# A change to a kernel

A Trainium2 kernel in raw Bass. Each change is traced through the code before it is run; then its result is given, and at the end why.

## The inputs

From the reference program:

~~~python
D_MODEL = 1024
BATCH = 1
SEQ = 128
DEPTH = 1
DEC_BATCH = 1
DEC_SEQ = 512
PAST_LEN = 256
GRID_W = 64
N_HEADS = 8
KV_HEADS = 2
Q_PER_KV = N_HEADS // KV_HEADS
HEAD_DIM = 64
ATTN_WIDTH = N_HEADS * HEAD_DIM
KV_WIDTH = KV_HEADS * HEAD_DIM
Q_BLOCK = 128
ROPE_THETA = 10000.0
ROPE_PAIRS = HEAD_DIM // 4
R_HEADS = 8
R_HEAD_DIM = 64
R_WIDTH = R_HEADS * R_HEAD_DIM
DECAY_RANK = 64
ICLR_RANK = 64
GATE_RANK = 128
R_IN_WIDTH = 3 * R_WIDTH + DECAY_RANK + ICLR_RANK + GATE_RANK
IN_WIDTH = ATTN_WIDTH + 2 * KV_WIDTH + R_IN_WIDTH + 2 * D_MODEL
D_FF = 2816
N_MOD = 6
NORM_EPS = 1e-6
GN_EPS = 64e-5
DECAY_OFFSET = 0.5
kernel_name = "hybrid_dit_attn_rwkv7_prefix_step"
~~~

The reference program's inputs, by name, type and shape:

~~~text
x_prompt: float32 [1, 128, 1024]
x_sample: float32 [1, 512, 1024]
cache_k: float32 [1, 1, 2, 256, 64]
cache_v: float32 [1, 1, 2, 256, 64]
state_rwkv: float32 [1, 1, 2, 8, 64, 64]
c: float32 [1, 1024]
c_ctx: float32 [1024]
w_ada: float32 [1, 1024, 6144]
b_ada: float32 [1, 6144]
norm1_g: float32 [1, 1024]
w_in: float32 [1, 1024, 4608]
q_norm_g: float32 [1, 64]
k_norm_g: float32 [1, 64]
rwkv_conv: float32 [1, 3, 1792]
rwkv_w0: float32 [1, 2, 512]
rwkv_w2: float32 [1, 2, 64, 512]
rwkv_a0: float32 [1, 2, 512]
rwkv_a2: float32 [1, 2, 64, 512]
rwkv_g2: float32 [1, 128, 512]
rwkv_k_k: float32 [1, 512]
rwkv_k_a: float32 [1, 512]
rwkv_r_k: float32 [1, 8, 64]
rwkv_ln_g: float32 [1, 512]
rwkv_ln_b: float32 [1, 512]
w_attn_br: float32 [1, 512, 1024]
w_rwkv_br: float32 [1, 512, 1024]
w_out: float32 [1, 1024, 1024]
norm2_g: float32 [1, 1024]
ffn_up: float32 [1, 1024, 5632]
ffn_conv: float32 [1, 3, 5632]
ffn_down: float32 [1, 2816, 1024]
final_norm_g: float32 [1024]
~~~

## The kernel

This version passes the check below. Parts that the changes do not touch are left out, as marked.

~~~python
from contextlib import ExitStack
import numpy as np
import concourse.bass as bass
from concourse import mybir
ALU = mybir.AluOpType
ACT = mybir.ActivationFunctionType
F32 = mybir.dt.float32
F32R = mybir.dt.float32r
AX = mybir.AxisListType.X
ds = bass.ds
P = 128
D = 1024
KD = D // P
T = 640
LAT, CTX = 512, 128
TP = 644
L0, C0 = 1, 514
HALF = TP // 2
FLAT = 512 - HALF
NT = T // P
NU = 14
FF = 22
NBLK_U, NBLK_Q, NBLK_G = 7, 3, 8
BLK_BR = NBLK_U + NBLK_Q + NBLK_G
BLK_OUT = BLK_BR + 4
BLK_UP = BLK_OUT + 4
NBLK = BLK_UP + FF
WEL = KD * 256
LEVELS = (2, 4, 8, 16, 32, 64)
# ... lines 30 to 35 stand in the diff
                    ("rconv", NU * 3), ("fconv", 2 * FF * 3), ("w0", 8), ("a0", 8), ("kk", 4), ("ka", 4),
                    ("rk", 4), ("lng", 4), ("lnb", 4)):
        at[name] = n
        n += w
    return at, n
def const_columns():
    at, n = {}, 0
    for name, w in (("ident", P), ("ones", P), ("blk", P), ("rot", P), ("sii", P), ("mar", 4 * P),
                    ("m1t", 2 * P), ("lev", len(LEVELS) * 2 * P), ("reset", T), ("cos", LAT), ("sin", LAT)):
        at[name] = n
        n += w
    return at, n
def constants():
    at, n = const_columns()
# ... lines 50 to 70 left out
    lev = []
# ... lines 72 to 87 left out
        self.eng, self.sem, self.base, self.n = eng, sem, 0, 0
# ... lines 89 to 94 left out
    def last(self, ins):
        self.need(self.do(ins))
    def enter(self, i, per):
        self.before, self.per = self.n + 0, per
# ... lines 99 to 103 left out
def build(nc, io):
# ... lines 105 to 107 left out
    par_d, con_d, x_d, wada_d, wblk_d, wdn_d = (io[k] for k in ("par", "con", "x", "wada", "wblk", "wdn"))
# ... lines 109 to 112 left out
    br_s = nc.dram_tensor("branch_scratch", [8, P, TP], F32, kind="Internal").ap()
    ctx = ExitStack()
    ctx.enter_context(nc.allow_non_contiguous_dma(reason="small layouts"))
    spot = [16512]
    top = 229344
    def sb(name, shape, dt=F32):
        n = 4 * int(np.prod(shape[1:]))
        t = nc.alloc_sbuf_tensor_at(name, shape, dt, offset=spot[0])
        spot[0] += (n + 31) // 32 * 32
        assert spot[0] <= top, (name, spot[0])
        return t
    def sem(name):
        return ctx.enter_context(nc.semaphore(name))
    ps = ctx.enter_context(nc.psum_tensor("ps", [P, 8, 512], F32))
    psf = ps[:, :, :].rearrange("p b n -> p (b n)")
    def bank(b, n=512, off=0):
        return psf[:, b * 512 + off:b * 512 + off + n]
    par = sb("par", [P, npar])
    con = sb("con", [P, ncon])
    onesr = sb("onesr", [P, P], F32R)
    modT = sb("modT", [P, 48, 2])
    sc1g = sb("sc1g", [P, KD, 2])
    sc2g = sb("sc2g", [P, KD, 2])
    g1h = sb("g1h", [P, KD, 2])
    g2h = sb("g2h", [P, KD, 2])
    silu_c = sb("silu_c", [P, KD, 2])
# ... lines 139 to 142 left out
    raw = [sb(f"raw{s}", [P, WEL]) for s in range(2)]
# ... lines 144 to 150 left out
    hf = [sb(f"hf{s}", [P, TP]) for s in range(2)]
    rs = sb("rs", [P, TP])
    xr = sqf
    norm_end = spot[0]
    hhi = [sb(f"hhi{k}", [P, TP], F32R) for k in range(KD)]
# ... lines 156 to 162 stand in the diff
    spot[0] = top - 4 * (6 * TP + 2 * T)
    qkv = sb("qkv", [P, 6, TP])
    keep_u = spot[0]
    wdad = sb("wdad", [P, T])
    gdT = sb("gdT", [P, T])
    spot[0] = h_end
# ... lines 169 to 173 left out
    spot[0] = common
# ... lines 175 to 180 left out
    arn = [sb(f"arn{s}", [P, TP]) for s in range(2)]
    rt1 = sb("rt1", [P, LAT])
# ... lines 183 to 188 stand in the diff
    prc = sb("prc", [P, 2, 4, P])
    ptc = sb("ptc", [P, 2, 4, P])
    aT = sb("aT", [P, 4, TP])
    assert spot[0] <= top - 4 * (6 * TP + 2 * T)
    spot[0] = common
# ... lines 194 to 203 left out
    after_kt, spot[0] = spot[0], kt_at
    rwo = [sb(f"rwo{s}", [P, TP]) for s in range(2)]
    spot[0] = after_kt
    ksum = [sb(f"ksum{s}", [P, T]) for s in range(2)]
    ecin = [sb(f"ecin{s}", [P, 3, 2, NT]) for s in range(2)]
    ecol = [sb(f"ecol{s}", [P, 3, 2, NT]) for s in range(2)]
# ... lines 210 to 215 stand in the diff
        abm.append(sb(f"abm{s}", [P, 2, 2, 2, P]))
        tm.append(sb(f"tm{s}", [P, 2, 2, P]))
        rm.append(sb(f"rm{s}", [P, 2, 2, P]))
        hm.append(sb(f"hm{s}", [P, 2, 2, P]))
        xa.append(sb(f"xa{s}", [P, 2, 4, 64]))
        bkt.append(sb(f"bkt{s}", [P, 2, 2, P]))
        slot_end = spot[0]
# ... lines 223 to 228 stand in the diff
    mn = [sb(f"mn{s}", [P, NT, 4, 64]) for s in range(2)]
    assert spot[0] <= keep_u, (spot[0], keep_u)
    spot[0] = temps_at
    tb = [sb(f"tb{j}", [P, T]) for j in range(11)]
    assert spot[0] <= keep_u, (spot[0], keep_u)
# ... lines 234 to 240 stand in the diff
    mhi = [sb(f"mhi{k}", [P, TP], F32R) for k in range(KD)]
    mlo = [sb(f"mlo{k}", [P, TP], F32R) for k in range(KD)]
    spot[0] = norm_end
    x1 = sb("x1", [P, KD, TP])
    x1_end = spot[0]
    h2hi = [sb(f"h2hi{k}", [P, TP], F32R) for k in range(KD)]
    h2lo = [sb(f"h2lo{k}", [P, TP], F32R) for k in range(KD)]
    af = sb("af", [P, FF, TP - 2])
    spot[0] = after_ring
# ... lines 250 to 255 left out
    spot[0] = x1_end
# ... lines 257 to 261 left out
    ident, blk1, rotm, ones = cc("ident"), cc("blk"), cc("rot"), cc("ones")
    sii = cc("sii").rearrange("p (h n) -> p h n", h=2)
    mar = cc("mar", 4 * P).rearrange("p (d a n) -> p d a n", d=2, a=2)
    m1t = cc("m1t", 2 * P).rearrange("p (d n) -> p d n", d=2)
    lev = cc("lev", len(LEVELS) * 2 * P).rearrange("p (l d n) -> p l d n", l=len(LEVELS), d=2)
    reset, cosT, sinT = cc("reset", T), cc("cos", LAT), cc("sin", LAT)
    def pc(name, i=0, n=1):
        return par[:, ds(PC[name] + i, n)]
    def halves(ap, n=TP):
        return ap[:, 0:HALF], ap[:, HALF:n]
    def out_halves(b, n=TP):
        at = b * 512 + FLAT
# ... lines 274 to 278 left out
    par_ld, con_ld, x_ld = sem("par_loaded"), sem("constants_loaded"), sem("x_loaded")
    ada_ld = [sem(f"ada_loaded{s}") for s in range(2)]
    w_ld = [sem(f"weights_loaded{s}") for s in range(2)]
    hi_done, lo_done = sem("weights_hi_split"), sem("weights_lo_split")
# ... lines 283 to 288 stand in the diff
    mod_done, setup_done = sem("mod_ready"), sem("derived_ready")
    dve, act = sem("vector_steps"), sem("scalar_steps")
    barrier = sem("phase_over")
# ... lines 292 to 294 left out
    cache_ld = sem("cache_loaded")
# ... lines 296 to 302 stand in the diff
    rw_ld = [sem(f"rwkv_loaded{s}") for s in range(2)]
# ... lines 304 to 311 left out
    dv_e = [sem(f"epilogue_vector{s}") for s in range(2)]
# ... lines 313 to 319 stand in the diff
    x1_ld = sem("x_again_loaded")
# ... lines 321 to 325 left out
    def phase_over(eng, n):
        eng.drain().then_inc(barrier, 1)
        eng.wait_ge(barrier, 4 * n)
# ... lines 329 to 333 left out
        return (it * NT + t) * len(names) + names.index(name) + 1
# ... lines 335 to 351 stand in the diff
                sp.dma_start(raw[s][:, :], wblk_d[2 * i + s]).then_inc(w_ld[s], 16)
        for s in range(2):
            sp.wait_ge(hi_done, NBLK - 1 + s)
            sp.wait_ge(lo_done, NBLK - 1 + s)
            sp.dma_start(raw[s][:, 0:512], wdn_d[s]).then_inc(wd_ld[s], 16)
        with sp.Fori(1, FF) as i:
            for s in range(2):
                sp.wait_ge(d_hi, 2 * i + s - 1)
                sp.wait_ge(d_lo, 2 * i + s - 1)
                sp.dma_start(raw[s][:, 0:512], wdn_d[2 * i + s]).then_inc(wd_ld[s], 16)
        for k in range(KD):
            sp.wait_ge(yo_done, k + 1)
            sp.dma_start(y_d[k], yout[k % 2][:, :]).then_inc(y_st[k % 2], 16)
        for s in range(2):
            sp.wait_ge(y_st[s], 16 * KD // 2)
    @block.gpsimd
    def _(gp):
# ... lines 369 to 389 left out
        gp.wait_ge(kv_st, 32)
        gp.wait_ge(a_st, 16)
        phase_over(gp, 3)
        for i in range(2):
            for s in range(2):
                for j in range(3):
                    gp.dma_start(uc[s][:, j, :], u_s[2 * i + s + 4 * j]).then_inc(rw_ld[s], 16)
                gp.dma_start(wcur[s][:, :, :], wlow_d[2 * i + s]).then_inc(rw_ld[s], 16)
                gp.dma_start(gcur[s][:, :], g2_d[2 * i + s]).then_inc(rw_ld[s], 16)
                gp.dma_start(stv[s][:, :, :], st_d[2 * i + s]).then_inc(rw_ld[s], 16)
            for s in range(2):
                gp.wait_ge(dv_s, 10 * i + s + 1)
                gp.dma_start(ns_d[2 * i + s], stf[s][:, :, :]).then_inc(ns_st, 16)
            for s in range(2):
                gp.wait_ge(rwo_done, 2 * i + s + 1)
                gp.dma_start(br_s[2 * i + s + 4], rwo[s][:, :]).then_inc(rw_st, 16)
            gp.wait_ge(ns_st, 32 * i + 32)
# ... lines 407 to 415 stand in the diff
            gp.dma_start(gld[f % 2][:, :, :], gate_s[f]).then_inc(gl_ld[f % 2], 16)
        gp.wait_ge(tile_done, 2 * BLK_OUT)
        gp.wait_ge(mf_done, KD)
        gp.wait_ge(m_lo, KD)
        gp.dma_start(x1[:, :, :], x_d).then_inc(x1_ld, 16)
        phase_over(gp, 5)
    @block.tensor
    def _(pe):
        def sum_squares(n):
            outs = out_halves(4)
            for k in range(KD):
                pe.wait_ge(sqs_done, n * KD + k + 1)
                for j, part in enumerate((sqh[k % 2], sql[k % 2])):
                    for o, x in zip(outs, halves(part)):
                        mm = pe.matmul(o, onesr[:, :], x, start=(k == 0 and j == 0), stop=(k == KD - 1 and j == 1))
                mm.then_inc(sq_used, 1)
        def dense_tile(s, j, ks, xh, xl, outs, width, stop=True):
            for n, k in enumerate(ks):
                hi = whi[s][:, k * width + j * P:k * width + j * P + P]
                lo = wlo[s][:, k * width + j * P:k * width + j * P + P]
                first, last = n == 0, n == len(ks) - 1
                for w, x in ((hi, xl[n]), (lo, xh[n]), (hi, xh[n])):
                    for o, v in zip(outs, halves(x)):
                        mm = pe.matmul(o, w, v, start=first, stop=last and w is hi and x is xh[n])
                    first = False
            return mm
        def dense_block(b, s, xh, xl):
            for j in range(2):
                if j == 0:
                    pe.wait_ge(lo_done, b + 1)
# ... lines 446 to 466 stand in the diff
            for s in range(2):
                dense_block(2 * i + s, s, hhi, hlo)
# ... lines 469 to 474 left out
        for j in range(5):
            at = 1024 * (j % 2)
# ... lines 477 to 480 left out
            pe.matmul(psf[:, at + 512:at + TP], blk1, asq[j % 2][:, 512:TP], start=True, stop=True).then_inc(ass_done, 1)
# ... lines 482 to 491 left out
        def scores(n):
            h, qt = n // 4, n % 4
# ... lines 494 to 498 left out
            for part in range(2):
                mm = pe.matmul(bank(2 * (n % 2) + 1, 256), q, kst[:, part, h // 4, 512:768], start=part == 0, stop=part == 1)
            mm.then_inc(s_done, 1)
        scores(0)
        for n in range(32):
            h, qt = n // 4, n % 4
            if n < 31:
                scores(n + 1)
# ... lines 507 to 517 stand in the diff
                for c in range(6):
                    mm = pe.matmul(bank(6 + h % 2)[rows], vt[:, c, 64 * (h // 4):64 * (h // 4) + 64],
                                   pt[h % 2][:, c, :], start=(c == 0), stop=(c == 5))
                mm.then_inc(o_done, 1)
        pe.wait_ge(exp_done, 32)
        for g in range(2):
            for j in range(4):
                h = 4 * g + j
                rows = slice(64 * (h % 2), 64 * (h % 2) + 64)
                mm = pe.matmul(bank(2 * g + j % 2, P, P * (j // 2)), qkv[rows, h // 2, C0:C0 + CTX], k2c[rows, g, :],
                               start=True, stop=True)
            mm.then_inc(s_done, 1)
        for g in range(2):
            pe.wait_ge(prob_done, 33 + g)
            for j in range(4):
                mm = pe.transpose(bank(4 + g, P, P * j), prc[:, g, j, :], ident)
            mm.then_inc(pt_done, 1)
# ... lines 535 to 537 left out
            for j in range(4):
                h = 4 * g + j
                rows = slice(64 * (h % 2), 64 * (h % 2) + 64)
                mm = pe.matmul(bank(6 + g, P, P * (j // 2))[rows], vt[:, 6, 64 * g:64 * g + 64], ptc[:, g, j, :],
                               start=True, stop=True)
            mm.then_inc(o_done, 1)
        phase_over(pe, 3)
        def chunk_stage(it, t, s, name):
# ... lines 546 to 550 left out
                pe.wait_ge(ac_g[s], at_stage(AC_ST, it, tt, n))
            if name == "KAB":
                if t == 0:
                    pe.wait_ge(dv_prep, 10 * it + 10)
                else:
                    dv("QY", t - 1)
                    ac("MN", t - 1)
                for n, src in enumerate((kt[s], bt[s])):
                    for d in range(2):
                        for h in range(2):
                            mm = pe.matmul(bank(b + 2 * n + h, 256, 256 * d), src[:, d, tok], ar[s][:, d, t, h, :, :],
                                           start=True, stop=True)
            elif name == "TR":
# ... lines 564 to 569 left out
                for d in range(2):
                    for n, src in enumerate((bt[s], kt[s])):
                        mm = pe.transpose(bank(b + 2, P, P * (2 * d + n)), src[:, d, tok], ident)
# ... lines 573 to 611 left out
            elif name == "MN":
                for d in range(2):
                    for h in range(2):
                        o = bank(b + 2, P, P * (2 * d + h))
                        pe.matmul(o, wu[s][:, d, 2 * h:2 * h + 2, :], bkt[s][:, d, 0, :], start=True, stop=False)
                        mm = pe.matmul(o, vz[s][:, 2 * h:2 * h + 2, :], bkt[s][:, d, 1, :], start=False, stop=True)
            mm.then_inc(pe_g[s], 1)
        pe.wait_ge(low_done, 1)
        with pe.Fori(0, 2) as it:
            for s in range(2):
                pe.wait_ge(rw_ld[s], 96 * it + 96)
                for j in range(5):
                    n = 5 * s + j
                    at = 1024 * (n % 2)
# ... lines 626 to 629 left out
                    else:
                        d, low = (j - 1) // 2, (j - 1) % 2
                        rows = slice(64 * low, 64 * low + 64)
# ... lines 633 to 638 stand in the diff
                        chunk_stage(it, t, s, name)
            for s in range(2):
                pe.wait_ge(ac_g[s], at_stage(AC_ST, it, NT - 1, "MN"))
                pe.wait_ge(dv_g[s], at_stage(DV_ST, it, NT - 1, "QY"))
                for d in range(2):
                    for h in range(2):
                        mm = pe.matmul(bank(4 * s + 3, 64, 64 * d)[64 * h:64 * h + 64], mn[s][:, 4, 2 * d + h, :],
                                       si[s][:, 4, d, h, :], start=True, stop=True)
                mm.then_inc(pe_s, 1)
            for j in range(3):
                for s in range(2):
                    pe.wait_ge(dv_s, 10 * it + 2 + 2 * j + s + 1)
                    for d in range(2):
                        t = j if d == 0 else 3 - j
                        for h in range(2):
                            mm = pe.matmul(bank(4 * s, 64, 64 * d)[64 * h:64 * h + 64], mn[s][:, t, 2 * d + h, :],
# ... lines 655 to 730 left out
    def _(ac):
        st = Steps(ac, act)
        def squares(n, src):
            for k in range(KD):
# ... lines 735 to 739 left out
                    ac.wait_ge(d_evac, k + 1)
# ... lines 741 to 750 stand in the diff
                    ac.wait_ge(h_done, n * KD + k - 1)
                for c, (a, w) in enumerate(((L0, LAT), (C0, CTX))):
# ... lines 753 to 758 stand in the diff
            ac.wait_ge(tile_done, 2 * b - 2)
            ac.wait_ge(w_ld[s], 8 * (b - s) + 16)
            split_hi(b, s)
        ac.wait_ge(par_ld, 16)
# ... lines 763 to 774 stand in the diff
            ac.wait_ge(w_ld[s], 16)
            split_hi(s, s)
        def conv_evac(n, j, wcol, fr, fa, conv_k):
# ... lines 778 to 781 left out
            ac.activation(fa[j][:, :], tile(2 * j), ACT.Identity, scale=wcol).then_inc(tile_evac, 1)
# ... lines 783 to 796 left out
        for b in range(NBLK_U + NBLK_Q, BLK_BR):
            if b + 1 < BLK_BR:
                next_hi(b + 1, (b + 1) % 2)
            for j in range(2):
# ... lines 801 to 804 left out
                ac.activation(gout[j][:, :], tile(2 * j), ACT.Tanh, scale=0.5).then_inc(tile_evac, 1)
        phase_over(ac, 2)
        for j in range(5):
# ... lines 808 to 813 left out
            at = 1024 * (j % 2)
            st.last(ac.activation(arn[j % 2][:, :], psf[:, at:at + TP], ACT.Ln, scale=1.0 / 64, bias=EPS))
            ac.activation(arn[j % 2][:, :], arn[j % 2][:, :], ACT.Exp, scale=-0.5).then_inc(arn_done, 1)
        ac.wait_ge(vt_done, 1)
        ac.activation(vt[:, 0:4, :], bank(6).rearrange("p (t n) -> p t n", t=4), ACT.Copy)
        ac.activation(vt[:, 6, :], bank(7, P), ACT.Copy).then_inc(vt_copied, 1)
        def head_out(h):
# ... lines 821 to 834 stand in the diff
            for j in range(4):
# ... lines 836 to 839 left out
        for g in range(2):
            ac.wait_ge(o_done, 9 + g)
# ... lines 842 to 847 stand in the diff
        with ac.Fori(0, 2) as it:
            for s in range(2):
# ... lines 850 to 853 left out
                ac.activation(tb[0][:, :], uk, ACT.Square, scale=pc("kk", 2 * it + s)).then_inc(ac_prep, 1)
                ac.wait_ge(pe_prep, 10 * it + 5 * s + 1)
                at = 1024 * (5 * s % 2)
                ac.activation(tb[1][:, :], psf[:, at:at + T], ACT.Ln, bias=1e-12).then_inc(prep_read, 1)
                ac.wait_ge(prep_read, 10 * it + 5 * s + 3)
                ac.activation(tb[1][:, :], tb[1][:, :], ACT.Exp, scale=-0.5).then_inc(ac_prep, 1)
                for d in range(2):
                    if d == 1:
                        ac.wait_ge(dv_prep, 10 * it + 5 * s + 3)
                    for j, (dst, bias) in enumerate(((tb[3], hw0), (tb[4], ha0))):
                        n = 1 + 2 * d + j
                        at = 1024 * ((5 * s + n) % 2)
                        ac.wait_ge(pe_prep, 10 * it + 5 * s + n + 1)
                        ac.activation(dst[:, :], psf[:, at:at + T], ACT.Tanh, scale=0.5,
# ... lines 868 to 877 stand in the diff
                        b = 4 * s
                        ac.wait_ge(pe_g[s], at_stage(PE_ST, it, t, name))
                        if name == "TR":
                            src = bank(b + 1, 2 * P).rearrange("p (d h n) -> p d h n", d=2, h=2)
                            for d in range(2):
                                ac.activation(xa[s][:, d, 0:4:3, :], src[:, d], ACT.Copy)
# ... lines 884 to 896 left out
            for s in range(2):
                at = (4 * s + 2) * 512
                ac.wait_ge(pe_e[s], 5 * it + 1)
                ac.activation(ep[s][0][:, :], psf[:, at:at + T], ACT.Copy).then_inc(ac_e[s], 1)
# ... lines 901 to 903 left out
            for s in range(2):
                at = (4 * s + 2) * 512
                ac.wait_ge(pe_e[s], 5 * it + 3)
                ac.activation(ep[s][2][:, :], psf[:, at:at + T], ACT.Ln, scale=1.0 / 64, bias=GN_EPS).then_inc(ln_done, 1)
                ac.wait_ge(ln_done, 2 * it + s + 1)
                ac.activation(ep[s][2][:, :], ep[s][2][:, :], ACT.Exp, scale=-0.5).then_inc(ac_e[s], 1)
# ... lines 910 to 921 stand in the diff
                if b < BLK_UP:
                    next_hi(b, b % 2)
            ac.wait_ge(mf_done, f + 1)
            ac.activation(mhi[f][:, :], m1[f % 2][:, :], ACT.Copy).then_inc(m_hi, 1)
        for b in range(BLK_OUT + 2, BLK_UP):
# ... lines 927 to 935 stand in the diff
            if split:
                next_hi(b + 2, s)
            ac.wait_ge(conv_done, 2 * j0 + NU + 2)
            ac.activation(ftg[:, :], fcg[:, :], ACT.Tanh, scale=0.5).then_inc(tg_done, 1)
        for j0 in range(2):
            up_block(BLK_UP + j0, j0, j0 % 2, j0 == 0, True)
# ... lines 942 to 946 left out
        def down_hi(n, s, k, first):
# ... lines 948 to 951 left out
            ac.activation(dhi[s][:, :], af[:, k, :], ACT.Copy).then_inc(d_hi, 1)
# ... lines 953 to 962 left out
    def _(dv):
        st = Steps(dv, dve)
        TT, STT, TS = dv.tensor_tensor, dv.scalar_tensor_tensor, dv.tensor_scalar
        def split_squares(n):
            for k in range(KD):
# ... lines 968 to 971 left out
                TT(sql[k % 2][:, :], sqf[k % 2][:, :], sqh[k % 2][:, :].bitcast(F32), ALU.subtract).then_inc(sqs_done, 1)
        def modulate(n, src, hi, lo):
            dv.wait_ge(rs_done, n + 1)
            for k in range(KD + 1):
                if k < KD:
                    if k >= 2:
# ... lines 978 to 985 stand in the diff
            TT(wlo[s][:, :], raw[s][:, :], whi[s][:, :].bitcast(F32), ALU.subtract).then_inc(lo_done, 1)
# ... lines 987 to 994 stand in the diff
        st.last(STT(sc, sc, 1.0, cin, ALU.add, ALU.mult))
        TS(sc, sc, 0.5, None, ALU.mult).then_inc(silu_done, 1)
        TS(hw0[:, :, :].rearrange("p k c -> p (k c)"), pc("w0", 0, 8), 0.5, None, ALU.mult)
        TS(ha0[:, :, :].rearrange("p k c -> p (k c)"), pc("a0", 0, 8), 0.5, None, ALU.mult)
        TS(kac[:, 0, :], pc("ka", 0, 4), 0.5, None, ALU.mult)
        TS(kac[:, 1, :], pc("ka", 0, 4), -0.5, 1.0, ALU.mult, ALU.add)
        TS(qg8[:, :], pc("qg"), 0.125, None, ALU.mult)
# ... lines 1002 to 1014 stand in the diff
        next_lo(1, 1)
        def convolve(n, j, taps, fr, fa, outs):
            dv.wait_ge(tile_evac, n + 3)
            st.last(STT(fa[j][:, 1:TP - 1], fr[j][:, 0:TP - 2], taps(0), fa[j][:, 1:TP - 1], ALU.mult, ALU.add))
# ... lines 1019 to 1021 left out
        def u_tile(n, j, dst, wait_stored):
# ... lines 1023 to 1047 left out
        for j in range(5):
# ... lines 1049 to 1071 left out
            else:
# ... lines 1073 to 1082 left out
                ins.then_inc(qst_done, 1)
        def score_max(n):
            dv.wait_ge(s_done, n + 1)
            dv.tensor_reduce(nmax[:, n:n + 1], psf[:, 1024 * (n % 2):1024 * (n % 2) + 768], AX, ALU.max, negate=True)\
                .then_inc(max_done, 1)
        score_max(0)
        for n in range(32):
# ... lines 1090 to 1102 stand in the diff
            for r in range(2):
                ins = dv.tensor_reduce(nmax[:, 32 + 4 * g + r:36 + 4 * g:2], bank(2 * g + r, 2 * P).rearrange("p (h n) -> p h n", h=2),
                                       AX, ALU.max, negate=True)
            ins.then_inc(max_done, 1)
        for g in range(2):
# ... lines 1108 to 1110 left out
            TT(prc[:, g], prc[:, g], r.unsqueeze(2).broadcast_to([P, 4, P]), ALU.mult).then_inc(prob_done, 1)
            dv.wait_ge(pt_done, 33 + g)
# ... lines 1113 to 1127 left out
        def prepare(it, s):
# ... lines 1129 to 1133 left out
            for d in range(2):
# ... lines 1135 to 1160 left out
                STT(bt[s][:, d, :], tb[1][:, :], 0.5, eb[:, :], ALU.mult, ALU.mult).then_inc(dv_prep, 1)
        def chunk_stage(it, t, s, name):
# ... lines 1163 to 1170 left out
            if name in ("AK", "AB"):
                dst, o = (akm, 0) if name == "AK" else (abm, 2)
                for h in range(2):
                    ins = TT(dst[s][:, :, h].rearrange("p d a n -> p d (a n)"), bank(b + o + h).rearrange("p (d n) -> p d n", d=2),
# ... lines 1175 to 1191 stand in the diff
                if l < NL - 1:
                    dv.wait_ge(dv_g[s], at_stage(DV_ST, it, t, "R0" if l == 0 else f"T{l - 1}"))
                    st.last(TT(t1, bank(b + 1), t1, ALU.add))
# ... lines 1195 to 1235 left out
        def epilogue(it):
# ... lines 1237 to 1242 left out
            for s in range(2):
                at = 4 * s * 512
# ... lines 1245 to 1253 left out
                for a, w, c in ((0, LAT, L0), (LAT, CTX, C0)):
                    ins = TT(rwo[s][:, c:c + w], psf[:, at + 1024 + a:at + 1024 + a + w], y[:, a:a + w], ALU.mult)
                ins.then_inc(rwo_done, 1)
        with dv.Fori(0, 2) as it:
# ... lines 1258 to 1263 stand in the diff
                        chunk_stage(it, t, s, name)
# ... lines 1265 to 1276 stand in the diff
        for f in range(KD):
            j = f % 2
            dv.wait_ge(tile_done, 2 * BLK_BR + f + 1)
# ... lines 1280 to 1283 left out
            STT(m2[j][:, :], gld[j][:, 1, :], 1.0, tile(4 * j + 2), ALU.add, ALU.mult).then_inc(tile_evac, 1)
            dv.wait_ge(tile_evac, 2 * BLK_BR + f + 3)
            TT(m1[j][:, :], m1[j][:, :], m2[j][:, :], ALU.add).then_inc(mf_done, 1)
# ... lines 1287 to 1292 left out
        for o in range(KD):
            dv.wait_ge(tile_done, 2 * BLK_OUT + o + 1)
            for c, (a, w) in enumerate(((L0, LAT), (C0, CTX))):
                ins = STT(x1[:, o, a:a + w], tile(2 * (o % 2))[:, a:a + w], g1h[:, o, c:c + 1], x1[:, o, a:a + w],
                          ALU.mult, ALU.add)
            ins.then_inc(tile_evac, 1)
            if o in (1, 3):
                next_lo(BLK_OUT + 2 + o // 2, (o // 2) % 2)
        phase_over(dv, 5)
# ... lines 1302 to 1310 stand in the diff
            if split:
                next_lo(b + 2, s)
            dv.wait_ge(tg_done, j0 + 1)
            st.last(STT(fcg[:, :], ftg[:, :], 1.0, fcg[:, :], ALU.add, ALU.mult))
            TT(af[:, j0, :], fcg[:, :], fcu[:, :], ALU.mult).then_inc(act_done, 1)
# ... lines 1316 to 1385 left out
def program(nc, arrays):
    io = {k: nc.dram_tensor(f"in_{k}", a.shape, F32, kind="ExternalInput").ap() for k, a in arrays.items()}
    io["outs"] = [nc.dram_tensor(f"out_{k}", s, F32, kind="ExternalOutput").ap() for k, s in OUTS]
# ... lines 1389 to 1402 left out
~~~

## The check

Each version is built for the chip and then run in the instruction-level simulator with its race detector on. The run must end, and the outputs must be finite and agree with the reference within bounds. A version can fail by a data race, a semaphore race, a deadlock, NaN or inf, wrong values, a read of memory that it has not written, or a refusal by the build. The simulator fills memory that was never written with NaN and refuses most reads of bytes that still belong to an earlier tile.

## Change 1, to the kernel above

~~~diff
--- before.py
+++ after.py
@@ -30,6 +30,7 @@
 EHALF = float(np.exp(-0.5)) / 2
 EPS, GN_EPS = 1e-6, 64e-5
 STEPS_RWKV = 114
+ADA_EARLY = 4
 def columns():
     at, n = {}, 0
     for name, w in (("c", 16), ("bada", 48), ("g1", 8), ("g2", 8), ("gf", 8), ("qg", 1), ("kg", 1),
@@ -156,7 +157,7 @@
     hlo = [sb(f"hlo{k}", [P, TP], F32R) for k in range(KD)]
     h_end = spot[0]
     xT = sb("xT", [P, KD, TP])
-    modrow = sb("modrow", [2, 6 * D])
+    modrow = sb("modrow", [2, 512 * ADA_EARLY])
     spot[0] = common
     adaw = [sb(f"adaw{s}", [P, KD, 512]) for s in range(2)]
     assert spot[0] <= after_ring
@@ -183,6 +184,7 @@
     rt2 = sb("rt2", [P, LAT])
     pr = [sb(f"pr{s}", [P, 768]) for s in range(2)]
     pt = [sb(f"pt{s}", [P, 6, LAT]) for s in range(2)]
+    rdiag = [sb(f"rdiag{s}", [P, P]) for s in range(2)]
     nmax = sb("nmax", [P, 40])
     lsum = sb("lsum", [P, 40])
     rsum = sb("rsum", [P, 40])
@@ -210,6 +212,7 @@
     si = [sb(f"si{s}", [P, NT, 2, 2, 64]) for s in range(2)]
     vz = [sb(f"vz{s}", [P, 4, 64]) for s in range(2)]
     akm, abm, tm, rm, hm, xa, bkt, ep = [], [], [], [], [], [], [], []
+    chunk_at = spot[0]
     for s in range(2):
         slot_at = spot[0]
         akm.append(sb(f"akm{s}", [P, 2, 2, 2, P]))
@@ -223,6 +226,12 @@
         spot[0] = slot_at
         ep.append([sb(f"ep{s}_{j}", [P, T]) for j in range(4)])
         spot[0] = slot_end
+    chunk_end = spot[0]
+    spot[0] = chunk_at
+    adl = [sb(f"adl{s}", [P, KD, 512]) for s in range(2)]
+    adrow = [sb(f"adrow{s}", [2, 512]) for s in range(2)]
+    assert spot[0] <= chunk_end
+    spot[0] = chunk_end
     wu = [h[:, :, :, :].rearrange("p d h (b n) -> p d (h b) n", b=2) for h in hm]
     temps_at = spot[0]
     qy = [sb(f"qy{s}", [P, NT, 2, 2, P]) for s in range(2)]
@@ -234,7 +243,7 @@
     spot[0] = after_ring
     bhi = [sb(f"bhi{k}", [P, TP], F32R) for k in range(8)]
     blo = [sb(f"blo{k}", [P, TP], F32R) for k in range(8)]
-    bld = [sb(f"bld{s}", [P, TP]) for s in range(2)]
+    bld = [sb(f"bld{s}", [P, TP]) for s in range(8)]
     gld = [sb(f"gld{s}", [P, 2, TP]) for s in range(2)]
     m1 = [sb(f"m1_{s}", [P, TP]) for s in range(2)]
     m2 = [sb(f"m2_{s}", [P, TP]) for s in range(2)]
@@ -283,6 +292,7 @@
     tile_done, tile_evac = sem("product_tile_done"), sem("product_tile_read")
     conv_done = sem("convolved")
     sq_done, sqs_done, sq_used, rs_done = sem("squares_ready"), sem("squares_split"), sem("squares_summed"), sem("rsqrt_ready")
+    hh_done = sem("modulated_hi")
     xr_done, hf_done, h_done = sem("normalized"), sem("modulated"), sem("modulated_split")
     ctanh_done, silu_done = sem("silu_tanh"), sem("silu_ready")
     ada_done, row_done, modt_done = sem("mod_row_product"), sem("mod_row_copied"), sem("mod_turned")
@@ -296,7 +306,7 @@
     asq_done, ass_done, arn_done, aqn_done, arot_done, aq_done = (
         sem("q_squares"), sem("q_square_sums"), sem("q_rsqrt"), sem("q_normed"), sem("q_rotated"), sem("q_roped"))
     vt_done, vt_copied = sem("v_turned"), sem("v_copied")
-    qst_done = sem("qk_parts")
+    qst_done, pt_copied_a = sem("qk_parts"), sem("probs_copied_by_scalar")
     s_done, max_done, exp_done, prob_done, pt_done, pt_copied, o_done, o_copied = (
         sem("scores"), sem("score_max"), sem("exponentials"), sem("probabilities"), sem("probs_turned"),
         sem("probs_copied"), sem("head_out"), sem("head_out_copied"))
@@ -313,7 +323,7 @@
     ac_e = [sem(f"epilogue_scalar{s}") for s in range(2)]
     ln_done = sem("variance_log")
     rwo_done, rw_st, ns_st = sem("rwkv_out"), sem("rwkv_stored"), sem("state_stored")
-    b_ld = [sem(f"branch_loaded{s}") for s in range(2)]
+    b_ld = [sem(f"branch_loaded{s}") for s in range(8)]
     gl_ld = [sem(f"gates_loaded{s}") for s in range(2)]
     b_hi, b_lo = sem("branch_hi"), sem("branch_lo")
     mf_done, m_hi, m_lo = sem("merged"), sem("merged_hi"), sem("merged_lo")
@@ -335,17 +345,28 @@
     @block.sync
     def _(sp):
         sp.dma_start(par[:, :], par_d).then_inc(par_ld, 16)
+        sp.dma_start(adaw[0][:, :, :], wada_d[0]).then_inc(ada_ld[0], 16)
         sp.dma_start(xT[:, :, :], x_d).then_inc(x_ld, 16)
-        for s in range(2):
-            sp.dma_start(adaw[s][:, :, :], wada_d[s]).then_inc(ada_ld[s], 16)
+        sp.dma_start(adaw[1][:, :, :], wada_d[1]).then_inc(ada_ld[1], 16)
+        for n in range(2, ADA_EARLY):
+            sp.wait_ge(ada_done, n - 1)
+            sp.dma_start(adaw[n % 2][:, :, :], wada_d[n]).then_inc(ada_ld[n % 2], 16)
         sp.dma_start(con[:, :], con_d).then_inc(con_ld, 16)
         for s in range(2):
             sp.dma_start(raw[s][:, :], wblk_d[s]).then_inc(w_ld[s], 16)
-        with sp.Fori(1, 6) as i:
-            for s in range(2):
-                sp.wait_ge(ada_done, 2 * i + s - 1)
-                sp.dma_start(adaw[s][:, :, :], wada_d[2 * i + s]).then_inc(ada_ld[s], 16)
-        with sp.Fori(1, NBLK // 2) as i:
+        with sp.Fori(1, BLK_BR // 2 + 1) as i:
+            for s in range(2):
+                sp.wait_ge(hi_done, 2 * i + s - 1)
+                sp.wait_ge(lo_done, 2 * i + s - 1)
+                sp.dma_start(raw[s][:, :], wblk_d[2 * i + s]).then_inc(w_ld[s], 16)
+        for n in range(ADA_EARLY, 12):
+            if n == ADA_EARLY:
+                sp.wait_ge(barrier, 12)
+            if n == ADA_EARLY + 4:
+                sp.wait_ge(rwo_done, 2)
+            sp.wait_ge(ada_done, n - 1)
+            sp.dma_start(adl[n % 2][:, :, :], wada_d[n]).then_inc(ada_ld[n % 2], 16)
+        with sp.Fori(BLK_BR // 2 + 1, NBLK // 2) as i:
             for s in range(2):
                 sp.wait_ge(hi_done, 2 * i + s - 1)
                 sp.wait_ge(lo_done, 2 * i + s - 1)
@@ -407,9 +428,7 @@
             gp.wait_ge(rw_st, 32 * i + 32)
         phase_over(gp, 4)
         for k in range(8):
-            if k >= 2:
-                gp.wait_ge(b_lo, k - 1)
-            gp.dma_start(bld[k % 2][:, :], br_s[k]).then_inc(b_ld[k % 2], 16)
+            gp.dma_start(bld[k][:, :], br_s[k]).then_inc(b_ld[k], 16)
         for f in range(KD):
             if f >= 2:
                 gp.wait_ge(mf_done, f - 1)
@@ -446,21 +465,27 @@
                     pe.wait_ge(hi_done, b + 1)
                 pe.wait_ge(tile_evac, 2 * b + j + 1)
                 dense_tile(s, j, range(KD), xh, xl, out_halves(2 * j), 256).then_inc(tile_done, 1)
+        def ada_block(n, s, w, b):
+            pe.wait_ge(ada_ld[s], 8 * (n - s) + 16)
+            pe.wait_ge(row_done, n + 1)
+            for k in range(KD):
+                mm = pe.matmul(bank(b + s)[0:2], silu_c[:, k, :], w[s][:, k, :], start=(k == 0), stop=(k == KD - 1))
+            mm.then_inc(ada_done, 1)
+        def ada_turn(n, m):
+            pe.wait_ge(row_done, n + 3)
+            for j in range(4):
+                mm = pe.transpose(bank(6, 2, 8 * m + 2 * j), adrow[m % 2][0:2, j * P:j * P + P], ident[0:2, 0:2])
+            mm.then_inc(modt_done, 1)
+        pe.wait_ge(silu_done, 1)
         pe.wait_ge(setup_done, 1)
         sum_squares(0)
-        pe.wait_ge(silu_done, 1)
-        with pe.Fori(0, 6) as i:
-            for s in range(2):
-                pe.wait_ge(ada_ld[s], 16 * i + 16)
-                pe.wait_ge(row_done, 2 * i + s + 1)
-                for k in range(KD):
-                    mm = pe.matmul(bank(2 + s)[0:2], silu_c[:, k, :], adaw[s][:, k, :],
-                                   start=(k == 0), stop=(k == KD - 1))
-                mm.then_inc(ada_done, 1)
-        pe.wait_ge(row_done, 14)
-        for j in range(48):
+        for n in range(ADA_EARLY):
+            ada_block(n, n % 2, adaw, 2)
+        pe.wait_ge(row_done, ADA_EARLY + 2)
+        pe.wait_ge(con_ld, 16)
+        for j in range(4 * ADA_EARLY):
             mm = pe.transpose(bank(6, 2, 2 * j), modrow[0:2, j * P:j * P + P], ident[0:2, 0:2])
-        mm.then_inc(modt_done, 1)
+        mm.then_inc(modt_done, ADA_EARLY - 1)
         phase_over(pe, 1)
         pe.wait_ge(h_done, KD)
         with pe.Fori(0, BLK_BR // 2) as i:
@@ -507,11 +532,14 @@
             pe.wait_ge(prob_done, n + 1)
             if n >= 1:
                 pe.wait_ge(pt_copied, n)
+                pe.wait_ge(pt_copied_a, n)
             for c in range(6):
-                mm = pe.transpose(psf[:, 2048 + c * P:2048 + c * P + P], pr[n % 2][:, c * P:c * P + P], ident)
+                mm = pe.matmul(bank(4 + c // 3, P, P * (c % 3)), pr[n % 2][:, c * P:c * P + P], rdiag[n % 2][:, :],
+                               start=True, stop=True)
             mm.then_inc(pt_done, 1)
             if qt == 3:
                 pe.wait_ge(pt_copied, n + 1)
+                pe.wait_ge(pt_copied_a, n + 1)
                 if h >= 2:
                     pe.wait_ge(o_copied, h - 1)
                 rows = slice(64 * (h % 2), 64 * (h % 2) + 64)
@@ -633,6 +661,12 @@
                         w, x = wcur[s][rows, d, :], wdad[rows, :]
                     pe.matmul(psf[:, at:at + 512], w, x[:, 0:512], start=True, stop=True)
                     pe.matmul(psf[:, at + 512:at + T], w, x[:, 512:T], start=True, stop=True).then_inc(pe_prep, 1)
+                    if j in (2, 4):
+                        m = 2 * s + j // 2 - 1
+                        if m:
+                            ada_turn(4 * it + ADA_EARLY + m - 1, m - 1)
+                        ada_block(4 * it + ADA_EARLY + m, m % 2, adl, 4)
+            ada_turn(4 * it + ADA_EARLY + 3, 3)
             for t in range(NT):
                 for name in PE_ST:
                     for s in range(2):
@@ -741,10 +775,12 @@
                 if k >= 2:
                     ac.wait_ge(sqs_done, n * KD + k - 1)
                 ac.activation(sqf[k % 2][:, :], src[:, k, :], ACT.Square).then_inc(sq_done, 1)
+            if n == 1:
+                next_hi(BLK_UP, 0)
             ac.wait_ge(sq_used, (n + 1) * KD)
             st.last(ac.activation(rs[:, :], tile(4), ACT.Ln, scale=1.0 / D, bias=EPS))
             ac.activation(rs[:, :], rs[:, :], ACT.Exp, scale=-0.5).then_inc(rs_done, 1)
-        def modulate(n, scale, shift_at):
+        def modulate(n, scale, shift_at, hi):
             for k in range(KD):
                 ac.wait_ge(xr_done, n * KD + k + 1)
                 if k >= 2:
@@ -753,6 +789,8 @@
                     ins = ac.activation(hf[k % 2][:, a:a + w], xr[k % 2][:, a:a + w], ACT.Identity,
                                         scale=scale[:, k, c:c + 1], bias=modT[:, shift_at + k, c:c + 1])
                 ins.then_inc(hf_done, 1)
+                ac.wait_ge(hf_done, n * KD + k + 1)
+                ac.activation(hi[k][:, :], hf[k % 2][:, :], ACT.Copy).then_inc(hh_done, 1)
         def split_hi(b, s):
             ac.activation(whi[s][:, :], raw[s][:, :], ACT.Copy).then_inc(hi_done, 1)
         def next_hi(b, s):
@@ -763,12 +801,11 @@
         ac.activation(silu_c[:, :, :].rearrange("p k c -> p (k c)"), pc("c", 0, 16), ACT.Tanh, scale=0.5).then_inc(ctanh_done, 1)
         squares(0, xT)
         ac.nop().then_inc(row_done, 2)
-        with ac.Fori(0, 6) as i:
-            for s in range(2):
-                ac.wait_ge(ada_done, 2 * i + s + 1)
-                ac.activation(modrow[0:2, ds((2 * i + s) * 512, 512)], bank(2 + s)[0:2], ACT.Copy).then_inc(row_done, 1)
+        for n in range(ADA_EARLY):
+            ac.wait_ge(ada_done, n + 1)
+            ac.activation(modrow[0:2, n * 512:n * 512 + 512], bank(2 + n % 2)[0:2], ACT.Copy).then_inc(row_done, 1)
         ac.wait_ge(mod_done, 1)
-        modulate(0, sc1g, 0)
+        modulate(0, sc1g, 0, hhi)
         phase_over(ac, 1)
         ac.nop().then_inc(tile_evac, 2)
         for s in range(2):
@@ -821,14 +858,23 @@
             rows = slice(64 * (h % 2), 64 * (h % 2) + 64)
             ac.wait_ge(o_done, h + 1)
             ac.activation(aT[rows, h // 2, L0:L0 + LAT], bank(6 + h % 2)[rows], ACT.Copy).then_inc(o_copied, 1)
+        def turned_half(n):
+            ac.wait_ge(pt_done, n + 1)
+            if n >= 8:
+                ac.wait_ge(o_done, n // 4 - 1)
+            ac.activation(pt[n // 4 % 2][:, 3:6, n % 4 * P:n % 4 * P + P], bank(5, 3 * P).rearrange("p (c n) -> p c n", c=3),
+                          ACT.Copy).then_inc(pt_copied_a, 1)
         for n in range(32):
             ac.wait_ge(max_done, n + 1)
             if n >= 2:
                 ac.wait_ge(pt_done, n - 1)
             ac.activation(pr[n % 2][:, :], psf[:, 1024 * (n % 2):1024 * (n % 2) + 768], ACT.Exp,
                           bias=nmax[:, n:n + 1], accum_out=lsum[:, n:n + 1]).then_inc(exp_done, 1)
+            if n:
+                turned_half(n - 1)
             if n % 4 == 1 and n > 4:
                 head_out(n // 4 - 1)
+        turned_half(31)
         head_out(7)
         for g in range(2):
             ac.wait_ge(max_done, 33 + g)
@@ -842,6 +888,11 @@
             ac.activation(aT[:, 2 * g:2 * g + 2, C0:C0 + CTX], bank(6 + g, 2 * P).rearrange("p (k n) -> p k n", k=2),
                           ACT.Copy).then_inc(o_copied, 1)
         phase_over(ac, 3)
+        def ada_row(it, m):
+            n = 4 * it + ADA_EARLY + m
+            ac.wait_ge(ada_done, n + 1)
+            ac.wait_ge(modt_done, n - 2)
+            ac.activation(adrow[m % 2][:, :], bank(4 + m % 2)[0:2], ACT.Copy).then_inc(row_done, 1)
         ac.activation(wdad[0:64, :], wdad[0:64, :], ACT.Tanh)
         ac.activation(gdT[:, :], gdT[:, :], ACT.Tanh, scale=0.5).then_inc(low_done, 1)
         ac.nop().then_inc(prep_read, 2)
@@ -868,10 +919,13 @@
                                       bias=bias[:, 2 * it + s, d:d + 1]).then_inc(prep_read, 1)
                     ac.wait_ge(dv_prep, 10 * it + 5 * s + 2 + 2 * d)
                     ci, cx = tb[6], tb[7]
+                    if d == 1 or s == 1:
+                        ada_row(it, 2 * s + d - 1)
                     for dst, src, sg in ((tb[8], cx, 1.0), (tb[9], ci, 1.0), (tb[10], ci, -1.0)) if d == 0 else \
                             ((tb[8], ci, -1.0), (tb[9], cx, -1.0), (tb[10], cx, 1.0)):
                         ac.activation(dst[:, :], src[:, :], ACT.Exp, scale=sg)
                     ac.activation(ecol[s][:, :, d, :], ecin[s][:, :, d, :], ACT.Exp).then_inc(ac_prep, 1)
+            ada_row(it, 3)
             for t in range(NT):
                 for name in AC_ST:
                     for s in range(2):
@@ -910,12 +964,12 @@
             for s in range(2):
                 ac.wait_ge(rwo_done, 2 * it + s + 1)
         phase_over(ac, 4)
-        for k in range(8):
-            ac.wait_ge(b_ld[k % 2], 16 * (k // 2 + 1))
-            ac.activation(bhi[k][:, :], bld[k % 2][:, :], ACT.Copy).then_inc(b_hi, 1)
         for b in range(BLK_BR, BLK_BR + 2):
             ac.wait_ge(w_ld[b % 2], 8 * (b - b % 2) + 16)
             split_hi(b, b % 2)
+        for k in range(8):
+            ac.wait_ge(b_ld[k], 16)
+            ac.activation(bhi[k][:, :], bld[k][:, :], ACT.Copy).then_inc(b_hi, 1)
         for f in range(KD):
             if f % 2 == 1:
                 b = BLK_BR + 2 + f // 2
@@ -927,9 +981,8 @@
             next_hi(b, b % 2)
         phase_over(ac, 5)
         squares(1, x1)
-        modulate(1, sc2g, 24)
-        for b in range(BLK_UP, BLK_UP + 2):
-            next_hi(b, b % 2)
+        modulate(1, sc2g, 24, h2hi)
+        next_hi(BLK_UP + 1, 1)
         def up_block(b, j0, s, first, split):
             for j in range(2):
                 conv_evac(2 * b + j, j, pc("fconv", 6 * j0 + 3 * j + 1), fraw, facc, None if first else 2 * j0 + NU + j - 1)
@@ -978,8 +1031,7 @@
                         dv.wait_ge(hf_done, n * KD + k - 1)
                     TT(xr[k % 2][:, :], src[:, k, :], rs[:, :], ALU.mult).then_inc(xr_done, 1)
                 if k:
-                    dv.wait_ge(hf_done, n * KD + k)
-                    st.last(dv.tensor_copy(hi[k - 1][:, :], hf[(k - 1) % 2][:, :]))
+                    dv.wait_ge(hh_done, n * KD + k)
                     TT(lo[k - 1][:, :], hf[(k - 1) % 2][:, :], hi[k - 1][:, :].bitcast(F32), ALU.subtract).then_inc(h_done, 1)
         def next_lo(b, s):
             dv.wait_ge(hi_done, b + 1)
@@ -987,8 +1039,7 @@
         def borders(t):
             for a, n in ((0, 1), (L0 + LAT, 1), (C0 + CTX, 2)):
                 dv.memset(t[:, a:a + n], 0.0)
-        dv.wait_ge(con_ld, 16)
-        dv.tensor_copy(onesr[:, :], ones).then_inc(setup_done, 1)
+        dv.memset(onesr[:, :].bitcast(F32), 1.0).then_inc(setup_done, 1)
         dv.wait_ge(par_ld, 16)
         dv.wait_ge(ctanh_done, 1)
         sc, cin = silu_c[:, :, :].rearrange("p k c -> p (k c)"), pc("c", 0, 16)
@@ -1002,13 +1053,15 @@
         for s in range(2):
             dv.memset(hf[s][:, :], 0.0)
         split_squares(0)
-        dv.wait_ge(modt_done, 1)
-        st.last(TT(modT[:, :, :], bank(6, 96).rearrange("p (k c) -> p k c", c=2),
-                   pc("bada", 0, 48).unsqueeze(2).broadcast_to([P, 48, 2]), ALU.add))
-        for dst, at, g in ((sc1g, 8, "g1"), (sc2g, 32, "g2")):
-            STT(dst[:, :, :], modT[:, at:at + KD, :], 1.0, pc(g, 0, KD).unsqueeze(2).broadcast_to([P, KD, 2]), ALU.add, ALU.mult)
-        TS(g1h[:, :, :], modT[:, 16:16 + KD, :], 0.5, None, ALU.mult)
-        TS(g2h[:, :, :], modT[:, 40:40 + KD, :], 0.5, None, ALU.mult).then_inc(mod_done, 1)
+        def mod_columns(at):
+            return TT(modT[:, ds(at, 16), :], bank(6, 32).rearrange("p (k c) -> p k c", c=2),
+                      pc("bada", at, 16).unsqueeze(2).broadcast_to([P, 16, 2]), ALU.add)
+        def one_plus(dst, at, g):
+            return STT(dst[:, :, :], modT[:, at:at + KD, :], 1.0, pc(g, 0, KD).unsqueeze(2).broadcast_to([P, KD, 2]),
+                       ALU.add, ALU.mult)
+        dv.wait_ge(modt_done, ADA_EARLY - 1)
+        st.last(mod_columns(0))
+        one_plus(sc1g, 8, "g1").then_inc(mod_done, 1)
         modulate(0, xT, hhi, hlo)
         phase_over(dv, 1)
         next_lo(0, 0)
@@ -1090,13 +1143,15 @@
             h, qt = n // 4, n % 4
             dv.wait_ge(exp_done, n + 1)
             st.last(dv.reciprocal(rsum[:, n:n + 1], lsum[:, n:n + 1]))
-            TS(pr[n % 2][:, :], pr[n % 2][:, :], rsum[:, n:n + 1], None, ALU.mult).then_inc(prob_done, 1)
+            if n >= 2:
+                dv.wait_ge(pt_done, n - 1)
+            TS(rdiag[n % 2][:, :], ident, rsum[:, n:n + 1], None, ALU.mult).then_inc(prob_done, 1)
             if n < 31:
                 score_max(n + 1)
             dv.wait_ge(pt_done, n + 1)
             if h >= 2:
                 dv.wait_ge(o_done, h - 1)
-            dv.tensor_copy(pt[h % 2][:, :, qt * P:qt * P + P], psf[:, 2048:2048 + 768].rearrange("p (c n) -> p c n", c=6))\
+            dv.tensor_copy(pt[h % 2][:, 0:3, qt * P:qt * P + P], bank(4, 3 * P).rearrange("p (c n) -> p c n", c=3))\
                 .then_inc(pt_copied, 1)
         for g in range(2):
             dv.wait_ge(s_done, 33 + g)
@@ -1175,17 +1230,14 @@
                              mar.rearrange("p d a n -> p d (a n)"), ALU.mult)
             elif name == "R0":
                 dv.wait_ge(dv_g[s], at_stage(DV_ST, it, t, "AB"))
-                for d in range(2):
-                    ins = TT(rm[s][:, d], abm[s][:, d, :, 0, :], m1t[:, d].unsqueeze(1).broadcast_to([P, 2, P]), ALU.mult)
-                st.last(ins)
+                st.last(TT(rm[s][:, :, :, :], abm[s][:, :, :, 0, :], m1t.unsqueeze(2).broadcast_to([P, 2, 2, P]), ALU.mult))
                 r4 = rm[s][:, :, :, :].rearrange("p d h n -> p (d h) n")
                 st.last(TT(r4, r4, ident.unsqueeze(1).broadcast_to([P, 4, P]), ALU.add))
                 ins = dv.transpose(tm[s][:, :, :, :].rearrange("p d h n -> p (d h n)"), rm[s][:, :, :, :].rearrange("p d h n -> p (d h n)"))
             elif name[0] == "E":
                 l = int(name[1])
-                for d in range(2):
-                    ins = TT(hm[s][:, d], bank(b, 256, 256 * d).rearrange("p (h n) -> p h n", h=2),
-                             lev[:, l, d].unsqueeze(1).broadcast_to([P, 2, P]), ALU.mult)
+                ins = TT(hm[s][:, :, :, :], bank(b).rearrange("p (d h n) -> p d h n", d=2, h=2),
+                         lev[:, l].unsqueeze(2).broadcast_to([P, 2, 2, P]), ALU.mult)
             elif name[0] == "T":
                 l = int(name[1])
                 t1, r1 = (x[s][:, :, :, :].rearrange("p d h n -> p (d h n)") for x in (tm, rm))
@@ -1258,6 +1310,8 @@
             st.enter(it, STEPS_RWKV)
             for s in range(2):
                 prepare(it, s)
+            dv.wait_ge(modt_done, 4 * it + ADA_EARLY + 3)
+            mod_columns(16 * it + 16).then_inc(mod_done, 1)
             for t in range(NT):
                 for name in DV_ST:
                     for s in range(2):
@@ -1265,12 +1319,16 @@
             states(it)
             epilogue(it)
             st.leave(2)
+        dv.wait_ge(mod_done, 3)
+        one_plus(sc2g, 32, "g2")
+        TS(g1h[:, :, :], modT[:, 16:16 + KD, :], 0.5, None, ALU.mult)
+        TS(g2h[:, :, :], modT[:, 40:40 + KD, :], 0.5, None, ALU.mult)
         phase_over(dv, 4)
+        for b in range(BLK_BR, BLK_BR + 2):
+            next_lo(b, b % 2)
         for k in range(8):
             dv.wait_ge(b_hi, k + 1)
-            TT(blo[k][:, :], bld[k % 2][:, :], bhi[k][:, :].bitcast(F32), ALU.subtract).then_inc(b_lo, 1)
-        for b in range(BLK_BR, BLK_BR + 2):
-            next_lo(b, b % 2)
+            TT(blo[k][:, :], bld[k][:, :], bhi[k][:, :].bitcast(F32), ALU.subtract).then_inc(b_lo, 1)
         def merged_lo(f):
             dv.wait_ge(m_hi, f + 1)
             TT(mlo[f][:, :], m1[f % 2][:, :], mhi[f][:, :].bitcast(F32), ALU.subtract).then_inc(m_lo, 1)
@@ -1302,9 +1360,9 @@
         for s in range(2):
             dv.memset(hf[s][:, :], 0.0)
         split_squares(1)
+        next_lo(BLK_UP, 0)
         modulate(1, x1, h2hi, h2lo)
-        for b in range(BLK_UP, BLK_UP + 2):
-            next_lo(b, b % 2)
+        next_lo(BLK_UP + 1, 1)
         def up_block(b, j0, s, split):
             for j, dst in ((0, fcu), (1, fcg)):
                 convolve(2 * b + j, j, lambda q, j=j: pc("fconv", 6 * j0 + 3 * j + q), fraw, facc, ((1, TP - 2, dst[:, :]),))
~~~

### Trace

1. Inventory, in diff order.
- `ADA_EARLY = 4`; `modrow` shrinks to [2, 2048].
- `rdiag[2]` is new in attention. `adl[2]` and `adrow[2]` overlay the chunk buffers from `chunk_at`. `bld` and `b_ld` go from 2 to 8.
- New semaphores are `hh_done` and `pt_copied_a`.
- SP: four early ada blocks, then weights to block 19, then ada 4..11 into `adl`, then the remaining weights.
- gpsimd: branch loads lose their `b_lo` wait.
- PE: `ada_block` and `ada_turn`; four ada blocks per trip inside the RWKV preparation (banks 4, 5, 6); probability turns become matmuls by `rdiag` into banks 4 and 5.
- ACT: makes the `hi` copies in `modulate`, half of the `pt` copies (bank 5), and `ada_row`; `next_hi(BLK_UP, 0)` moves earlier.
- DVE: memset of `onesr`, `mod_columns`, `rdiag`, merged R0 and E instructions, late `sc2g/g1h/g2h`, reordered `next_lo`.

2. Space of `adl`. Each `adl` is 8·512·4 = 16384 bytes and each `adrow` 2048, so 36864 in all. A chunk slot is 4096+4096+2048·5 = 18432, twice that 36864. `assert spot[0] <= chunk_end` holds with equality.

3. Start-up order. Can SP block itself? `sp.wait_ge(ada_done, n - 1)` for n=2,3 needs 1 and 2. By then PE needs `silu_done`, `setup_done`, `row_done`, x, `par` and the first two `adaw` loads, and `onesr` no longer needs `con`. `con` is loaded next, and PE waits `con_ld` before `ident`. DVE lost its own `con_ld` wait, but its later reads of `ident` and the other constants follow `phase_over(dv, 1)`, which PE joins only after `con_ld`. The memset writes 1.0 through a `bitcast(F32)`; the value is exact, and the Trainium skill does not say how the builder treats that producer.

4. Ada counters. `row_done` starts at 2 and is 6 after four early rows. `ada_block(n)` waits n+1, meaning row n-2 was copied out of its bank. n=4 needs 5; n=8 needs 9 and `ada_ld[0]` 8·8+16 = 80, five loads of 16. `modt_done` is 3 after the early part and n after turn n. `ada_row` waits n-2, which frees `adrow[m % 2]`. The DVE wait 4·it+7 gives 7 and 11. An increment of 3 on a transpose is unusual, as the overview page of the Trainium skill speaks of 1 for compute semaphores; the printed code already uses increments of 2 on nops, so this stays a small residual doubt.

5. `adl` against the chunk buffers. n=4 loads wait `barrier` 12, so phase 3 memory is finished. n=8 waits `rwo_done` 2, the last epilogue write for both slots of trip 0. Chunk writes of each trip depend on `pe_g` from matmuls issued after the ada matmuls on PE; MATMULs complete in program order by the Trainium skill's TensorE page. These bytes are ordered.

6. Weights on SP. The first loop runs i=1..9, blocks 2..19; the second i=10..23, blocks 20..47. Block 19 needs only `hi_done` and `lo_done` 18, which phase 2 delivers. SP then reaches the `adl` loads, and later weight blocks do not hold back the RWKV phase. No cycle appears.

7. Attention. `rdiag[n%2]` is rewritten after `pt_done` n-1, so matmul n-2 has read it. DVE reads bank 4 and ACT bank 5, and PE waits both `pt_copied` and `pt_copied_a` before the next turn. For n=3, PE waits `pt_copied_a` 4, given by ACT in its trip n=4 after exp(4); scores(4) were issued already, so ACT advances. `head_out(0)` comes at n=5, after that copy. The context transposes into bank 5 follow `pt_copied_a` 32 from n=31. No fault there.

8. PSUM in the RWKV preparation. Preparation matmuls use `at = 1024 * (n % 2)`, banks 0..3. Ada uses banks 4, 5 and turns into bank 6, columns 0..31. In trip 1 the first ada matmul is held by the n=8 load, itself behind `rwo_done` 2, so the epilogue's reads of banks 6 and 7 are over. Entry is sound.

9. Exit from bank 6: who holds PE until DVE has read the turned columns? DVE runs `prepare(it, 0)`, `prepare(it, 1)`, then `dv.wait_ge(modt_done, 4 * it + ADA_EARLY + 3)` and `mod_columns(16 * it + 16).then_inc(mod_done, 1)`, reading `bank(6, 32)`. PE runs `ada_turn(4 * it + ADA_EARLY + 3, 3)` and goes straight to `chunk_stage`. At t=0, KAB waits only `pe.wait_ge(dv_prep, 10 * it + 10)`. Its output is `bank(b + 2 * n + h, 256, 256 * d)`; for s=1, b=4 as ACT's `b = 4 * s` shows, so n=1, h=0 writes all of bank 6.

10. Does the `dv_prep` wait cover that read? Increments of `dv_prep` belong to `prepare`, five per slot: ACT waits 2+2·d within a slot, and the last printed one is the `bt` STT for d=1. The tenth is therefore raised at the end of `prepare(it, 1)`, before `mod_columns`. In trip 0 the value 10 can be reached while DVE is still waiting for `modt_done` 7. PE then raises 7 with turn 3, and runs KAB for s=0 (eight matmuls) and for s=1 with no further wait printed. `mod_done` is awaited by ACT before the first `modulate` and by DVE after the loop, never by PE in the printed code.

11. Could another wait order it? KAB's `dv("QY", t - 1)` and `ac("MN", t - 1)` are only in the else branch for t > 0. The left-out lines at the head of `chunk_stage` sit among its helper definitions and cannot be read, but the lines naming the stage's condition at t=0 are printed in full. `ada_turn(…, 3)` waits `row_done`, an ACT count, which frees banks 4 and 5 but says nothing about DVE's read of bank 6. DVE reads bank 6 only after PE's signal, so PE gets ahead without any return signal. The TR stage of s=1 also writes bank 6, through `bank(b + 2, …)`.

12. The consequence is a TensorE write and a VectorE read of the same bank, all quadrants, unordered. The Trainium skill's PSUM page makes that a collision if they overlap, and the old columns are destroyed if PE is first. Trip 1 has the same gap.

13. Remaining places. Merged R0: `abm[:, :, :, 0, :]` is (d, h, n) and `m1t.unsqueeze(2)` broadcasts over h, as before; one `st.last` as before, so 114 steps stand. E likewise with `lev[:, l]`. `next_hi(BLK_UP, 0)` needs `tile_done` 50, already reached in phase 5, and DVE's `next_lo` follows it without a cycle. `g1h`, `g2h` and `sc2g` are written before `phase_over(dv, 4)`. `bld` with eight slots needs no reuse wait; its space is left to the assertion in `sb`, and the sum is not worked out here.

14. Weighing: the unclosed place is bank 6 between `mod_columns` and KAB of slot 1, with no return wait on any schedule, so the race detector should report it in the first RWKV trip. The doubts over the increment of 3 and the `onesr` producer rank well below. The forecast is a data race in PSUM.

Verdict before the run: it fails with a data race (chance of passing: 12 in 100).

### Result

The version failed with a data race.

~~~text
PsumBankConflict: PSUM bank conflict (core 0): PE WRITE(ps) and the earlier DVE READ(ps) both use PSUM bank 6, partitions 0-31, and nothing orders them: the earlier instruction is DVE instruction #401 and engine PE is only synchronized with DVE instructions through #400.
Prior Instruction I-6522 : DVE TensorTensor out=[dt.float32@modT_52_set:R[DVE_tmp_6537][[96, 128], [1, 32]]] in=[dt.float32@ps_set+3072:[[4096, 128], [1, 32]], dt.float32@par_49_set:R[DVE_tmp_6529][[300, 128], [1, 16], [0, 2]]] op=AluOpType.add  update:S[mod_ready]++1
Current Instruction I-1656 :  PE Matmult out=[dt.float32@ps_set+3072:[[4096, 128], [1, 256]]] in=[dt.float32@ar1_145_set:[[5120, 128], [1, 256]], dt.float32@bt1_147_set:[[1280, 128], [1, 128]]] start_tensor_calc=True stop_tensor_calc=True tile_size=(128, 128) tile_position=(0, 0) 
~~~

## Trying a fix

Steps 9 to 12 found this fault. The prior instruction, DVE #401, is `mod_columns`, reading bank 6 and raising `mod_ready`; the current one is the KAB matmul of `ar1` and `bt1`, 256 columns wide. PE's knowledge ends at #400, so it needs the `mod_done` count of this trip.

~~~diff
--- before.py
+++ after.py
@@ -668,4 +668,5 @@
                         ada_block(4 * it + ADA_EARLY + m, m % 2, adl, 4)
             ada_turn(4 * it + ADA_EARLY + 3, 3)
+            pe.wait_ge(mod_done, it + 2)
             for t in range(NT):
                 for name in PE_ST:
~~~

`mod_done` is 1 after the early part and gains 1 per trip, so `it + 2` counts exactly this trip's read. DVE's `mod_columns` needs `modt_done` 7 or 11, which PE raises just before the new wait, so no cycle arises. The third increment follows PE's first wait through `modt_done` 11. No space changes. A second fault later in trip 1 or in the reordered phases remains the main doubt. Chance of passing: 86 in 100.

The patched version passed the check.

The pass confirms that the wait on `mod_done` orders KAB after `mod_columns` in both trips and that it closes no cycle; it was not run on a chip. It cures the fault. It also holds slot 0's KAB, which writes banks 0 to 3 and needs no such wait, so that possible overlap with DVE's read is given up; a wait for `s == 1` at t=0 inside KAB would keep it.

## Why change 1 failed

The rule that decides the case stands in the message and on the Trainium skill's PSUM page: two engines that use one bank and quadrant must be ordered. Before the change all modulation columns were turned and read in the first phase, and `phase_over(pe, 1)` and `phase_over(dv, 1)` stood between that read and every KAB. By the PSUM page a chip would be harmed if the accesses overlapped (collision, wrong data); a PE write landing first would also destroy the columns.

The trace in hindsight. Steps 9 to 11 decided it and hold: step 9 asked who holds PE until the turned columns are read, step 10 showed how far `dv_prep` counts, and step 11 looked for another wait.

The patched version keeps the `modt_done` increment of 3, the `onesr` memset through a bitcast and the eight `bld` slots, so the doubts of steps 3, 4 and 13 are settled for the build and the simulator, not for a chip. Step 11 noted the left-out head of `chunk_stage`; the message shows that no line there ordered this pair.

To carry over. When new work borrows a PSUM bank between two phases, look for what orders the next use of that bank by another engine after the borrower's last access: a wait that counts that access, or a chain of waits that leads back to it. A semaphore raised by the same reading engine before that read does not cover it.
